# A change to a kernel

A Trainium2 kernel in Tile. Each change is traced through the code before it is run; then its result is given, and at the end why.

## The inputs

From the reference program:

~~~python
D_MODEL = 1024
BATCH = 1
SEQ = 256
DEPTH = 1
GRID_W = 64
CTX_LEN = 256
MLA_HEADS = 8
MLA_NOPE = 64
MLA_ROPE = 32
MLA_QK = MLA_NOPE + MLA_ROPE
MLA_V = 64
Q_LORA = 384
KV_LORA = 256
NA_HEADS = 8
NA_DIM = 64
NA_WIN_H = 8
NA_WIN_W = 16
MIX_WIDTH = MLA_HEADS * MLA_V + NA_HEADS * NA_DIM
Q_COLS = Q_LORA + NA_HEADS * NA_DIM
KV_COLS = KV_LORA + MLA_ROPE + 2 * NA_HEADS * NA_DIM
N_GROUPS = 4
EXPERTS_PER_GROUP = 4
N_EXPERTS = N_GROUPS * EXPERTS_PER_GROUP
TOP_K_IN_GROUP = 2
D_EXPERT = 512
Q_BLOCK = 128
ROPE_THETA = 10000.0
NORM_EPS = 1e-6
MASK_VALUE = -1e30
CHUNK = 64
D_MIX = D_MODEL
HEAD_DIM = 64
N_HEADS_A = 8
N_HEADS_B = 8
D_A = N_HEADS_A * HEAD_DIM
D_B = N_HEADS_B * HEAD_DIM
SG_BLOCK = 128
D_FF = 2816
CONV_W = 3
EPS = 1e-6
D_IN = 2 * D_A + 3 * D_B + N_HEADS_B
_drawn_inputs = setup_inputs
def setup_inputs(seed=0):
    out = dict(first_inputs(seed))
    for name, value in second_inputs(seed + 1).items():
        if name != "x":
            out[name + "_2"] = value
    return out
def setup_inputs(seed=0):
    import zlib
    import numpy as np
    out = dict(_drawn_inputs(seed))
    spreads = {}
    factors = {'b_mod': 2.728,
     'norm_attn_g': 8.0,
     'norm_ffn_g': 4.956,
     'q_a_norm_g': 8.0,
     'kv_a_norm_g': 8.0,
     'na_rel_bias': 4.467,
     'b_router_group': 8.0,
     'b_router_expert': 8.0,
     'norm_mix_g_2': 3.508,
     'sg_ln_g_2': 7.938,
     'norm_ffn_g_2': 11.191,
     'b_conv_2': 22.955,
     'norm_final_g_2': 21.554,
     'sg_b_2': 3.254}
    for name, (base, spread) in spreads.items():
        noise = np.random.default_rng([zlib.crc32(name.encode()), seed]).standard_normal(out[name].shape)
        drawn = base * np.exp(spread * noise) if base else spread * noise
        out[name] = __import__('jax').numpy.asarray(drawn.astype(out[name].dtype))
    for name, factor in factors.items():
        out[name] = (out[name] * factor).astype(out[name].dtype)
    return out
~~~

## The kernel

This version passes the check below. Parts that the changes do not touch are left out, as marked.

~~~python
import math
from contextlib import ExitStack
import numpy as np
import concourse.bass as bass
import concourse.tile as tile
from concourse import mybir
F32 = mybir.dt.float32
F32R = mybir.dt.float32r
I32 = mybir.dt.int32
AF = mybir.ActivationFunctionType
OP = mybir.AluOpType
AX = mybir.AxisListType
PSUM = bass.MemoryType.PSUM
P = 128
D = 1024
KD = 8
T = 256
# ... lines 18 to 20 left out
CAP = 64
# ... lines 22 to 24 left out
class Cols:
    def __init__(self):
        self.at, self.parts, self.n = {}, [], 0
    def add(self, name, a):
        a = np.asarray(a)
        if a.shape[0] < P:
            a = np.concatenate([a, np.zeros((P - a.shape[0],) + a.shape[1:], a.dtype)])
        a = a.reshape(P, -1)
        self.at[name] = (self.n, self.n + a.shape[1])
        self.parts.append(a)
        self.n += a.shape[1]
    def array(self):
        return np.ascontiguousarray(np.concatenate(self.parts, axis=1))
def _consts():
    c, ca, cz = Cols(), Cols(), Cols()
    f = np.float32
    c.add("ident", np.eye(P, dtype=f))
    t = np.arange(P)
    c.add("sel", (t[:, None] % 32 == np.arange(2)[None, :]).astype(f))
    c.add("before", (t[:, None] < t[None, :]).astype(f))
    s = np.arange(T)
    cz.add("upto0", (t[:, None] <= s[None, :]).astype(f))
    cz.add("upto1", (t[:, None] + P <= s[None, :]).astype(f))
    cz.add("causal", np.where(t[None, :] <= t[:, None], 0.0, NEG).astype(f))
    cz.add("pick", -(t[:, None] % 32 == np.arange(8)[None, :]).astype(f))
    q = np.arange(P) % 64
    k = np.arange(64)
    st = np.clip(q - 8, 0, 48)
    ok = (k[None, :] >= st[:, None]) & (k[None, :] < st[:, None] + 16)
    ca.add("win", np.where(ok, 0.0, NEG).astype(f))
    half = 16
    inv = (f(10000.0) ** (-np.arange(0, half, 2, dtype=f) / f(half))).astype(f)
    pos = np.arange(T)
    ang = np.concatenate([(pos // 64).astype(f)[:, None] * inv, (pos % 64).astype(f)[:, None] * inv], axis=1)
    cos, sin = np.cos(ang).astype(f), np.sin(ang).astype(f)
    ca.add("cos", cos.reshape(2, P, 16).transpose(1, 0, 2))
# ... lines 61 to 66 stand in the diff
    v = np.asarray(v).reshape(-1, P)
    return v.T
def _mmaj(w):
    k, m = w.shape[0] // P, w.shape[1] // P
    a = w.reshape(k, P, m, P).transpose(2, 1, 0, 3).reshape(m, P, k * P)
# ... lines 72 to 77 left out
def _pad(a):
    return np.concatenate([a, np.zeros((P, 2048 - a.shape[1]), a.dtype)], axis=1)[None]
# ... lines 80 to 91 left out
PRE_LAG = 2
DECAY_AT = ['', '', 't', 'c', '', 'd0', 'd4', '']
WARM_Z = 8
NORM_AT = (0, 2)
ATTEND = ['d2 s0 g1 g0 s1', 'd6 g2 g3', 's2', 's3', '', '', '', '']
# ... lines 97 to 103 stand in the diff
         "B6 C5 B7 A7 C6 C7")
MANUAL = {mybir.EngineType.PE}
WPB = 2
RAW = 4
BIG = 13
def layout(i):
    g = {k: np.asarray(v) for k, v in i.items()}
# ... lines 111 to 116 stand in the diff
    v.add("b_mod", _col(g["b_mod"][0]))
    for n in ("norm_attn_g", "q_a_norm_g", "norm_ffn_g", "kv_a_norm_g", "norm_mix_g_2", "norm_ffn_g_2"):
        v.add(n, _col(g[n][0]))
    v.add("final_norm_g", _col(g["final_norm_g"]))
# ... lines 121 to 124 left out
    br = np.concatenate([g["b_router_group"][0], g["b_router_expert"][0]])
    v.add("b_router", np.broadcast_to(br, (P, 20)))
# ... lines 127 to 129 left out
    out["vec"] = v.array()
    VEC_AT.update(v.at)
    out["xT"] = np.ascontiguousarray(g["x"][0].T.reshape(KD, P, T).transpose(1, 0, 2))
    out["cT"] = np.ascontiguousarray(g["ctx"][0].T.reshape(KD, P, T).transpose(1, 0, 2))
# ... lines 134 to 136 left out
    out["wmod"] = np.ascontiguousarray(np.concatenate([m1, m23], axis=0))
# ... lines 138 to 145 left out
        _pad(np.concatenate([q2, kr2], axis=1)),
# ... lines 147 to 155 left out
    out["wA"] = np.ascontiguousarray(np.concatenate(wa, axis=0))
    rb = np.pad(g["na_rel_bias"][0][:, 4:11].transpose(1, 0, 2), ((0, 0), (0, 0), (48, BW - 48 - 31)))
    out["relb"] = np.tile(rb.reshape(1, -1), (64, 1))
    we = np.empty((NE, 6, P, 2048), np.float32)
# ... lines 160 to 162 left out
    out["wE"] = we
# ... lines 164 to 174 left out
    ]
    out["wC"] = np.ascontiguousarray(np.concatenate(wc, axis=0))
    out["sgw"] = np.ascontiguousarray(g["sg_w_2"][0].transpose(2, 0, 1))
    out["sgb"] = np.ascontiguousarray(g["sg_b_2"][0])
# ... lines 179 to 185 stand in the diff
    mm = nc.tensor.matmul
    dbg = dbg or {}
    def dump(name, ap):
        if name in dbg:
            nc.sync.dma_start(dbg[name], ap)
    with ExitStack() as top:
        def pool(st, name, bufs=1, side="left", **kw):
            return st.enter_context(tc.tile_pool(name=name, bufs=bufs, side=side, reuse_waits="tile", **kw))
        cp = pool(top, "cp")
        pool(top, "gapW").tile([P, 16], F32, name="gapW")
        wp = pool(top, "wp", bufs=WPB)
        pool(top, "gapH").tile([P, 16], F32, name="gapH")
        ho = pool(top, "ho")
        rawp = pool(top, "rawp", bufs=RAW, side="right")
        psp = top.enter_context(tc.tile_pool(name="psp", bufs=8, space=PSUM))
        top.enter_context(tc.manual_schedule(engines=MANUAL))
        X = cp.tile([P, KD, T], F32, name="X")
        V = cp.tile([P, vec.shape[1]], F32, name="V")
        C = cp.tile([P, consts.shape[1]], F32, name="C")
        vcut, ccut = vat["norm_attn_g"][1], cat["sel"][1]
        nc.sync.dma_start(V[:, :vcut], vec[:, :vcut])
        nc.sync.dma_start(X, xT)
        nc.gpsimd.dma_start(C[:, :ccut], consts[:, :ccut])
# ... lines 209 to 211 left out
        def warm(func, after_):
            follow(nc.scalar.activation(junk, eps, func), after_)
# ... lines 214 to 220 left out
        def cst(name):
            a, b = cat[name]
            return C[:, a:b]
        ident = cst("ident")
# ... lines 225 to 233 left out
        after = [None]
        hold = []
        def follow(d, e):
            tc.add_manual_dep(d.ins, e.ins.name, order_only, reason="first things first")
# ... lines 238 to 242 left out
        def pieces(n, cuts):
            return [(n * i // cuts, n * (i + 1) // cuts) for i in range(cuts)]
        def load(src, n=2048, pl=None, cuts=1):
            t = (pl or rawp).tile([P, 2048], F32, name=nm_("raw"), tag="raw")
            for a, b in pieces(n, cuts):
                queue(nc.sync.dma_start(t[:, a:b], src[:, a:b]))
            return t
        splitpools = [wp]
        turn = [0]
        def split(src, n=2048, pl=None):
            return halves(load(src, n, pl), n)
        def halves(raw, n=2048, slots=None, step=1024, on=None):
            out = []
            for a in range(0, n, step):
                b = min(a + step, n)
                if slots is None:
                    pl = splitpools[turn[0] % len(splitpools)]
                    turn[0] += 1
                    hl = pl.tile([P, 2048], F32R, name=nm_("w"), tag="w")
                else:
                    hl = slots.tile([P, 2048], F32R, name=nm_("whl"), tag="raw")
                h, l = hl[:, :1024], hl[:, 1024:]
                hc = nc.scalar.copy(h[:, : b - a], raw[:, a:b])
                after[0] = (on or nc.vector).tensor_sub(l[:, : b - a], raw[:, a:b], h[:, : b - a])
                if hold:
# ... lines 268 to 270 left out
                    follow(hc, g[0])
                    follow(after[0], g[1])
                out.append((h, l))
            return out
        def pairhl(name):
            return (ho.tile([P, KD, T], F32R, name=name + "H", tag="tH"), ho.tile([P, KD, T], F32R, name=name + "L", tag="tL"))
# ... lines 277 to 281 left out
        def moe_chunk(i):
            p, r = divmod(i, 12)
            return wE[2 * p + r % 2, r // 2]
        def square_sum(acc_, m, src, pl, tag):
            if m == 0:
                nc.scalar.activation(acc_, src, AF.Square)
            else:
                sq = pl.tile([P, acc_.shape[-1]], F32, name=nm_("sq"), tag=tag)
                return nc.scalar.activation(sq, src, AF.Square), nc.vector.tensor_add(acc_, acc_, sq)
        def rstd_cols(sums, n, col):
# ... lines 292 to 295 left out
            return nc.scalar.activation(col, pc[:, :nb], AF.Sqrt, bias=eps, scale=1.0 / n), nc.vector.reciprocal(col, col)
        def spread(col):
            nb = col.shape[-1]
            pb = bank()
            for b in range(nb):
                mm(pb[:, b * P:(b + 1) * P], col[:, b:b + 1].to_broadcast([P, P]), ident, start=True, stop=True)
            return pb
        sr = ExitStack()
        with ExitStack() as sa:
            ap = pool(sa, "ap")
            big = pool(sr, "big", bufs=BIG, side="right")
            def bigt(shape, name, dt=F32):
                n = int(np.prod(shape[1:]))
                t = big.tile([P, 2048], dt, name=name, tag="raw")
                t = t[:shape[0], :n]
                if len(shape) == 3:
                    return t.rearrange("p (a b) -> p a b", a=shape[1])
                if len(shape) == 4:
                    return t.rearrange("p (a b c) -> p a b c", a=shape[1], b=shape[2])
                return t
# ... lines 316 to 349 left out
            with ExitStack() as sp:
# ... lines 351 to 376 left out
                col = pp.tile([P, 4], F32, name="colA")
# ... lines 378 to 397 left out
                def gemv(c):
                    raw = mraw[c] if c in mraw else load(wmod[c])
# ... lines 400 to 422 left out
                def ready_w(group):
                    c = {"A": 0, "B": 3, "C": 4}[group]
                    raw = wraw[c] if c in wraw else load(wA[c])
# ... lines 426 to 548 left out
            lexp = [None]
# ... lines 550 to 553 left out
                pt = ar.tile([P, 512], F32, name=nm_("P"), tag="P", bufs=LEAD + 1)
# ... lines 555 to 558 left out
            class Unit:
# ... lines 560 to 579 left out
                def turn(self):
                    pt = bank()
                    for kb in range(4):
                        nc.tensor.transpose(pt[:, kb * P:(kb + 1) * P], self.p[:, kb * P:(kb + 1) * P], ident)
                    self.pS = ar.tile([P, 512], F32, name=nm_("pS"), tag="pS", bufs=4)
                    nc.scalar.copy(self.pS, pt)
            def values(ua, ub):
                pair, b, na = ua.pair, ua.b, ua.na
                tb = slice(b * P, (b + 1) * P)
# ... lines 589 to 597 left out
            def attend(na, fills, every, extra):
# ... lines 599 to 604 left out
                for i, u in enumerate(us):
# ... lines 606 to 627 left out
            def ukv_v(b):
                ps = bank()
                tb = slice(b * P, (b + 1) * P)
# ... lines 631 to 635 left out
            def uq(g):
                ws_ = halves(load(wA[10 + g], 1152), 1152, step=768)
                for b in range(2):
                    pqs[b, g] = bank()
                    tb = slice(b * P, (b + 1) * P)
# ... lines 641 to 646 left out
            def uq_rope(b, g):
                cb = cs[:, b:b + 1].to_broadcast([P, 4, 16])
                sb_ = sn[:, b:b + 1].to_broadcast([P, 4, 16])
                qt = ar.tile([P, 4, 96], F32, name=nm_("qt"), tag="qt", bufs=2)
# ... lines 651 to 653 left out
                for lo, ca, cb_, op in ((64, cb, sb_, OP.subtract), (80, sb_, cb, OP.add)):
                    ta = ar.tile([P, 4, 16], F32, name=nm_("ta"), tag="ta", bufs=1)
                    tb_ = ar.tile([P, 4, 16], F32, name=nm_("tb"), tag="tb", bufs=1)
# ... lines 657 to 661 left out
            def uq_turn(b, g):
                pt = bank()
                for j in range(4):
                    nc.tensor.transpose(pt[:96, j * P:(j + 1) * P], qts[b, g][:, j], ident)
                gates.append(nc.scalar.activation(QM[:, 4 * g:4 * g + 4, b * P:(b + 1) * P], pt[:96].rearrange("p (j t) -> p j t", j=4), AF.Copy,
                                                  scale=96 ** -0.5))
            ukv = []
            def fill(what):
                for w in what.split():
# ... lines 671 to 677 left out
                    else:
                        if not ukv:
                            ukv.extend(split(wA[9]))
# ... lines 681 to 694 left out
            bigB = [None]
# ... lines 696 to 698 left out
            def moe_next():
                i = moe_q[0]
                moe_q[0] += 1
                n = i - len(KIND)
# ... lines 703 to 709 stand in the diff
                    tc.add_manual_dep(d.ins, (used[n] if n >= 0 else moe_gate[0]).ins.name, complete, reason="prefetch")
                return t
            w_raw = {c: load(wA[c]) for c in (12, 13)}
            w_raw.update({c: load(wA[c]) for c in (14, 15)})
            ws = {}
            def w_out_tile(c0, ks, m, then=None):
# ... lines 716 to 719 left out
                for i, k in enumerate(ks):
                    s = slice((m % 2) * 512 + i * P, (m % 2) * 512 + (i + 1) * P)
                    mm3(ps[:, :T], (h[:, s], l[:, s]), (oH[:, k], oL[:, k]), i == 0, i == 3)
                nc.vector.scalar_tensor_tensor(X[:, m], ps[:, :T], mod2[:, m:m + 1], X[:, m], op0=OP.mult, op1=OP.add)
# ... lines 724 to 734 left out
        sb = ExitStack()
        bp = pool(sb, "bp")
        br = pool(sb, "br", bufs=2)
        bigB.append(pool(sb, "bigB", bufs=3))
# ... lines 739 to 744 stand in the diff
        ws[14], ws[15] = halves(w_raw[14]), halves(w_raw[15], slots=bigB[-1])
        wr = vv("w_router").rearrange("p (k n) -> p k n", n=20)
        wrG = sgt[:, 0:160].rearrange("p (k n) -> p k n", n=20)
        nc.vector.tensor_mul(wrG, wr, G2.unsqueeze(2).to_broadcast([P, KD, 20]))
        wrS = sgt[:, 160:320].rearrange("p (k n) -> p k n", n=20)
        nc.vector.tensor_mul(wrS, wr, mod2[:, 8:16].unsqueeze(2).to_broadcast([P, KD, 20]))
# ... lines 751 to 753 left out
        tks = {}
        acc2 = mix[:, 0:T]
        sqs = [mix[:, T:2 * T], mix[:, 2 * T:3 * T]]
# ... lines 757 to 778 left out
        for g in range(2):
            for b in range(2):
                tks[g, b] = bank()
                for k in range(4):
                    nc.tensor.transpose(tks[g, b][:, k * P:(k + 1) * P], X[:, 4 * g + k, b * P:(b + 1) * P], ident)
        ready.extend(moe_next() for _ in range(len(KIND) - moe_q[0]))
        dump("x1", X)
        with sb:
            def small(shape, name, dt=F32):
                return bp.tile([P] + shape, dt, name=name)
            def bc(ap_, n):
                return ap_.unsqueeze(len(ap_.shape)).to_broadcast(list(ap_.shape) + [n])
            col = small([2], "colB")
            for b in range(2):
                sq_ = nc.scalar.activation(col[:, b:b + 1], lgs[b][:, 32:33], AF.Sqrt, bias=eps, scale=1.0 / D)
            warm(AF.Exp, sq_)
            nc.vector.reciprocal(col, col)
            L, ex = [sgt[:, o:o + 40].rearrange("p (b g j) -> p b g j", b=2, j=4) for o in (320, 360)]
            for b in range(2):
                nc.vector.scalar_tensor_tensor(L[:, b].rearrange("p g j -> p (g j)"), lgs[b][:, 0:20], col[:, b:b + 1], lg0, op0=OP.mult, op1=OP.add)
            gF = vv("final_norm_g")
            nc.vector.tensor_mul(gFM, gF, vv("norm_mix_g_2"))
            prio = cst("prio").rearrange("p (b g j) -> p b g j", b=2, j=4)
            mx_ = small([2, 5], "mx_")
# ... lines 803 to 812 stand in the diff
            oh = small([2, 5, 4], "oh")
            nc.vector.tensor_tensor(oh, e1, bc(mx_, 4), op=OP.is_equal)
            d2 = small([2, 5, 4], "d2")
            nc.vector.scalar_tensor_tensor(d2, oh, NEG, L, op0=OP.mult, op1=OP.add)
            mx2 = small([2, 5], "mx2")
            nc.vector.tensor_reduce(mx2, d2, axis=AX.X, op=OP.max)
            nc.vector.tensor_tensor(e1, d2, bc(mx2, 4), op=OP.is_equal)
            nc.vector.tensor_mul(e1, e1, prio)
            nc.vector.tensor_reduce(mx2, e1, axis=AX.X, op=OP.max)
            nc.vector.tensor_tensor(e1, e1, bc(mx2, 4), op=OP.is_equal)
# ... lines 823 to 825 left out
            sel = small([2, 4, 4], "sel")
            nc.vector.tensor_mul(sel, top, bc(goh, 4))
            self_ = sel.rearrange("p b g j -> p (b g j)")
            sel = sel.rearrange("p b g j -> p b (g j)")
            rk = bank()
            mm(rk[:, 0:32], cst("before"), self_, start=True, stop=False)
            mm(rk[:, 16:32], ones, sel[:, 0], start=False, stop=True)
            place = small([2, 16], "place")
            nc.vector.scalar_tensor_tensor(place, sel, -1000.0, rk[:, 0:32].rearrange("p (b n) -> p b n", b=2), op0=OP.mult, op1=OP.add)
# ... lines 835 to 847 stand in the diff
            nc.vector.tensor_reduce(den[:, :, 0:1], ex[:, :, 0:1], axis=AX.X, op=OP.add)
            nc.vector.reciprocal(den, den)
            cw = small([2, 4], "cw")
# ... lines 851 to 857 stand in the diff
                mm(rk2[:, 0:16], ones, sel[:, 1], start=False, stop=True)
                most = small([1], "most")
                nc.vector.tensor_reduce(most, rk2[:, 0:16], axis=AX.X, op=OP.max)
                nc.vector.tensor_copy(mosti, most)
                over = d2.rearrange("p b g j -> p (b g j)")[:, :32].rearrange("p (b n) -> p b n", b=2)
                nc.vector.scalar_tensor_tensor(over, place, float(CAP) - 1000.0, comb, op0=OP.is_ge, op1=OP.mult)
                ovT = sgt[:16, :T]
                ot = bank()
                for b in range(2):
                    nc.tensor.transpose(ot[:16, b * P:(b + 1) * P], over[:, b], ident)
                nc.vector.tensor_copy(ovT, ot[:16, :T])
                nc.gpsimd.dma_start(ovD, ovT)
                dump("comb", comb)
            mosti = small([1], "mosti", I32)
            ovD = tc.dram_tile([16, T], F32, name="ovD")
            pend = None
            def combine(yH, yL, ST, then=None):
                for m in range(KD):
# ... lines 876 to 878 left out
                    mm(o, yH[:, m * P:(m + 1) * P], ST, start=True, stop=False)
                    mm(o, yL[:, m * P:(m + 1) * P], ST, start=False, stop=True)
                    if m % 2 == 1:
                        for mi in (m - 1, m):
                            e = nc.vector.scalar_tensor_tensor(X[:, mi], ps[:, (mi % 2) * T:(mi % 2 + 1) * T], mod2[:, 24 + mi:25 + mi], X[:, mi],
                                                               op0=OP.mult, op1=OP.add)
# ... lines 885 to 893 left out
            YY = bigt([P, 2, D], "YY", F32R)
            yH, yL = YY[:, 0], YY[:, 1]
            def affine(dst, src, k, on_vector):
                if on_vector:
                    nc.vector.tensor_scalar(dst, src, G2[:, k:k + 1], mod2[:, 8 + k:9 + k], op0=OP.mult, op1=OP.add)
                else:
                    nc.scalar.activation(dst, src, AF.Identity, scale=G2[:, k:k + 1], bias=mod2[:, 8 + k:9 + k])
# ... lines 901 to 910 stand in the diff
            for p in range(8):
                def pairmm(ps, c0):
                    for hf in range(2):
                        wa, wb = next_pair()
                        for kk in range(4):
                            k = 4 * hf + kk
                            s = slice(kk * 512, (kk + 1) * 512)
                            la = mm(ps[0:64], XE[:, k, 0:64], wa[:, s], start=k == 0, stop=k == KD - 1)
                            lb = mm(ps[64:128], XE[:, k, 64:128], wb[:, s], start=k == 0, stop=k == KD - 1)
                        freed(la, lb)
                if p == 1:
                    late_routing()
                pg = bank()
# ... lines 924 to 937 stand in the diff
                pairmm(pu, 2)
                if 0 < p < 7:
                    combine(*pend)
                sg = sgt
                nc.scalar.activation(sg, pg, AF.Silu)
                hd = sgt.rearrange("p (f t) -> p f t", f=4)
                for hf in range(2):
                    o = slice(hf * 256, hf * 256 + 256)
                    nc.vector.scalar_tensor_tensor(sg[:, o], sg[:, o], wt, pu[:, o], op0=OP.mult, op1=OP.mult)
                for hf in range(2):
                    o = slice(hf * 256, hf * 256 + 256)
                    pt = bank()[:, :256]
                    for i in range(2):
                        nc.tensor.transpose(pt[:, i * P:(i + 1) * P], hd[:, 2 * hf + i], ident)
                    nc.scalar.copy(sg[:, o], pt)
                if p < 7:
                    slots_of(p + 1)
                    gather(p + 1)
                pd = [bank(), bank()]
                for hf in range(2):
                    wa, wb = next_pair()
                    for ff in range(2):
                        f = 2 * hf + ff
                        for n in range(2):
                            s = slice(ff * D + n * 512, ff * D + (n + 1) * 512)
# ... lines 963 to 965 left out
                for n in range(2):
                    o = slice(n * 512, (n + 1) * 512)
                    ylast = (nc.scalar.copy(yH[:, o], pd[n]), nc.vector.tensor_sub(yL[:, o], pd[n], yH[:, o]))
                pend = (yH, yL, ST)
                if p == 2:
                    n_most = nc.values_load(mosti[0:1, 0:1], min_val=0, max_val=T)
                if p == 6:
                    last[0] = None
# ... lines 974 to 983 stand in the diff
                        with tc.For_i(0, NE, 1) as e:
                            nc.gpsimd.dma_start(cr, ovD[bass.ds(e, 1)].to_broadcast([P, T]))
                            def dload(c):
                                t = fw[c % 2]
                                nc.sync.dma_start(t, wE[bass.ds(e, 1), c].rearrange("o p n -> p (o n)"))
                                return t
                            wg = [dload(0), dload(1)]
                            for f in range(4):
                                pg = bank()
                                for k in range(KD):
                                    s = slice((k % 4) * 512 + f * P, (k % 4) * 512 + (f + 1) * P)
# ... lines 995 to 997 left out
                            for f in range(4):
                                pu = bank()
                                for k in range(KD):
                                    s = slice((k % 4) * 512 + f * P, (k % 4) * 512 + (f + 1) * P)
# ... lines 1002 to 1005 left out
                            for m in range(KD):
                                ps = bank()
                                for f in range(4):
                                    s = slice((f % 2) * D + m * P, (f % 2) * D + (m + 1) * P)
                                    mm(ps[:, :T], wd[f // 2][:, s], hid[:, f], start=f == 0, stop=f == 3)
                                nc.vector.scalar_tensor_tensor(X[:, m], ps[:, :T], mod2[:, 24 + m:25 + m], X[:, m], op0=OP.mult, op1=OP.add)
            hH, hL = pairhl("z")
            pre = []
            raw0 = load(wC[0], cuts=2)
            hlast = list(ylast)
            def pre_high(i):
                hl = wp.tile([P, 2048], F32R, name=nm_("w"), tag="w")
                pre.append((hl[:, :1024], hl[:, 1024:]))
                return nc.scalar.copy(pre[i][0], raw0[:, i * 1024:(i + 1) * 1024])
            def pre_low(i, on):
                return on.tensor_sub(pre[i][1], raw0[:, i * 1024:(i + 1) * 1024], pre[i][0])
            def operands(k, e):
                if k in PRE_AT:
                    follow(pre_high(PRE_AT.index(k)), hlast[0])
                follow(e, hlast[1])
                hlast[0] = nc.scalar.activation(hH[:, k], X[:, k], AF.Copy, scale=gFM[:, k:k + 1])
# ... lines 1027 to 1031 left out
            for i, on in enumerate((nc.vector, nc.gpsimd)):
                low = pre_low(i, on)
                if i == 0:
                    follow(low, hlast[1])
                    hlast[1] = low
            for k in range(KD):
                if k in ON_POOL:
                    xg = sqs[ON_POOL.index(k) % 2]
                    nc.gpsimd.tensor_mul(xg, X[:, k], gFM[:, k:k + 1].to_broadcast([P, T]))
                    nc.gpsimd.tensor_sub(hL[:, k], xg, hH[:, k])
                else:
                    d = nc.vector.scalar_tensor_tensor(hL[:, k], X[:, k], gFM[:, k:k + 1], hH[:, k], op0=OP.mult, op1=OP.subtract)
                    follow(d, hlast[1])
# ... lines 1045 to 1049 left out
        with ExitStack() as sc:
            rawC = pool(sc, "rawC", bufs=2, side="right")
            wpC = pool(sc, "wpC", bufs=2, side="right")
            splitpools[:] = [wpC, wpC, wp, wp]
# ... lines 1054 to 1056 left out
            cr = pool(mst, "cr1", bufs=2)
            seq = [rawp, rawp, rawC, rawp, rawp, rawC]
            wq = [0]
            def csplit(i):
# ... lines 1061 to 1063 left out
                return split(wC[i], pl=seq[wq[0] % 6])
            def proj2_pair(wa, wb, lag):
                ps = [bank(), bank()]
                for _, i, k in sorted([(k, 0, k) for k in range(KD)] + [(k + lag, 1, k) for k in range(KD)]):
                    h, l = (wa, wb)[i]
                    s = slice(k * P, (k + 1) * P)
# ... lines 1070 to 1077 left out
            def proj2(hl):
                ps = bank()
                h, l = hl
                for k in range(KD):
                    s = slice(k * P, (k + 1) * P)
                    mm3(ps[:, :T], (h[:, s], l[:, s]), (hH[:, k], hL[:, k]), k == 0, k == KD - 1)
                return ps
            def tokproj(c0, meanwhile={}):
                pw = [bank(), bank()]
                for c in range(2):
                    ch = csplit(c0 + c)
                    for kk in range(4):
                        k = 4 * c + kk
                        h, l = ch[kk // 2]
                        s = slice((kk % 2) * 512, (kk % 2 + 1) * 512)
                        for b in range(2):
                            tb = slice(b * P, (b + 1) * P)
# ... lines 1095 to 1099 left out
            nc.gpsimd.dma_start(lnr, sgln[0:1].to_broadcast([P, 512]))
            sbr = mx.tile([P, 4, P], F32, name="sbr")
            sbv = sgb.rearrange("(j two) t -> two j t", two=2)
            for r in range(2):
                nc.gpsimd.dma_start(sbr[64 * r:64 * r + 64], sbv[r:r + 1].to_broadcast([64, 4, P]))
            sw = mx.tile([P, 8, P], F32, name="sw")
            nc.gpsimd.dma_start(sw, sgw)
            nc.gpsimd.memset(sw[64:128, :, 0:64], 0.0)
            CZ = mx.tile([P, constsZ.shape[1]], F32, name="CZ")
            nc.gpsimd.dma_start(CZ, constsZ)
# ... lines 1110 to 1120 left out
            def squares(k):
                sq = acc2 if k == 0 else dec.rearrange("p a b -> p (a b)")[:, (k % 6) * 512:(k % 6 + 1) * 512].rearrange("p (a b) -> p a b", a=2)
                nc.scalar.activation(sq[:, 0], X[:, k], AF.Square)
                nc.scalar.activation(sq[:, 1], X[:, k], AF.Square, scale=gF[:, k:k + 1])
# ... lines 1125 to 1133 left out
            for k in range(KD):
                s = slice(k * 8, (k + 1) * 8)
# ... lines 1136 to 1140 left out
            def norms():
# ... lines 1142 to 1145 left out
                nc.vector.tensor_scalar(r1c, pc[:, 0:2], 1.0 / D, EPS, op0=OP.mult, op1=OP.add)
# ... lines 1147 to 1208 left out
            def gate_tok(pw):
                for b in range(2):
                    nc.scalar.activation(va[:, b * 8:(b + 1) * 8].rearrange("p g d -> p (g d)"), pw[b], AF.Gelu,
                                         scale=rzc[:, b:b + 1])
                st = mx.tile([P, 16], F32, name="st")
# ... lines 1214 to 1301 left out
            for b in range(2):
                nc.scalar.activation(vb[:, b], pw[b], AF.Copy, scale=rzc[:, b:b + 1])
            wt = csplit(10) + csplit(11)
            pss = [bank() for _ in range(4)]
            def w_out_part(i, part):
                h, l = wt[i]
                for k in range(4 * part, 4 * part + 4):
                    s = slice(k * P, (k + 1) * P)
# ... lines 1310 to 1315 left out
            for k in range(KD):
                nc.vector.scalar_tensor_tensor(X[:, k], X[:, k], gF[:, k:k + 1], r1, op0=OP.mult, op1=OP.mult)
# ... lines 1318 to 1321 left out
            for c in range(0, 4, 2):
                if c:
                    wt = csplit(10 + c) + csplit(11 + c)
                    pss = [bank() for _ in range(4)]
                for i in range(4):
# ... lines 1327 to 1331 left out
                    flast = (nc.scalar.activation(fH[:, m], X[:, m], AF.Copy, scale=gN[:, m:m + 1]),
                             nc.vector.scalar_tensor_tensor(fL[:, m], X[:, m], gN[:, m:m + 1], fH[:, m], op0=OP.mult, op1=OP.subtract))
# ... lines 1334 to 1339 left out
            for k in range(KD):
                for b in range(2):
                    mm(yo[b][k // 4][:, (k % 4) * P:(k % 4 + 1) * P], X[:, k, b * P:(b + 1) * P], ident, start=k % 4 == 0, stop=False)
# ... lines 1343 to 1345 left out
            sq_ = nc.scalar.activation(colD, pc[:, 0:2], AF.Sqrt, bias=eps, scale=1.0 / D)
# ... lines 1347 to 1350 left out
            cr = pool(sc, "cr2", bufs=2)
            pool(sc, "gapD").tile([P, 16], F32, name="gapD")
            wpD = pool(sc, "wpD", bufs=4)
            hH, hL = fH, fL
            rD = cc.tile([P, T], F32, name="rD")
            gfr = cc.tile([P, D], F32, name="gfr")
            nc.gpsimd.dma_start(gfr, gfin[0:1].to_broadcast([P, D]))
            wcv = vv("w_conv").rearrange("p (j n) -> p j n", j=3)
            bcv = vv("b_conv")
            def ff_up(i):
# ... lines 1361 to 1366 left out
                for v, ps in enumerate(pss):
                    n = i + NF * v
                    a = cr.tile([P, T], F32, name=f"a{i}{v}", tag="a", bufs=6)
                    t = cr.tile([P, T], F32, name=f"t{i}{v}", tag="t", bufs=4)
                    nc.vector.tensor_mul(t, ps[:, :T], rD)
                    nc.scalar.activation(a, t, AF.Identity, bias=bcv[:, n:n + 1], scale=wcv[:, 2, n:n + 1])
                    nc.vector.scalar_tensor_tensor(a[:, 1:], t[:, 0:T - 1], wcv[:, 1, n:n + 1], a[:, 1:], op0=OP.mult, op1=OP.add)
                    nc.vector.scalar_tensor_tensor(a[:, 2:], t[:, 0:T - 2], wcv[:, 0, n:n + 1], a[:, 2:], op0=OP.mult, op1=OP.add)
# ... lines 1375 to 1379 left out
                mH = cr.tile([P, T], F32R, name=f"mH{i}", tag="mH", bufs=3)
                mL = cr.tile([P, T], F32R, name=f"mL{i}", tag="mL", bufs=3)
# ... lines 1382 to 1384 left out
            def ff_down(i, m):
# ... lines 1386 to 1388 left out
                for b in range(2):
                    tb = slice(b * P, (b + 1) * P)
                    for n in range(2):
                        s = slice(n * 512, (n + 1) * 512)
# ... lines 1393 to 1406 left out
            for b in range(2):
                s2 = cr.tile([P, 2], F32, name=f"s2{b}", tag="s2")
                sm = cr.tile([P, 1], F32, name=f"sm{b}", tag="sm")
                yt = cr.tile([P, D], F32, name=f"yt{b}", tag="yt")
                for n in range(2):
                    o = slice(n * 512, (n + 1) * 512)
                    sq = cr.tile([P, 512], F32, name=f"fsq{b}{n}", tag="fsq")
                    d = nc.scalar.activation(sq, yo[b][n], AF.Square, accum_out=s2[:, n:n + 1])
                    if b:
                        follow(d, root)
                    scaled = nc.vector.tensor_mul(yt[:, o], yo[b][n], gfr[:, o])
                follow(scaled, nc.vector.tensor_add(sm, s2[:, 0:1], s2[:, 1:2]))
                root = nc.scalar.activation(sm, sm, AF.Sqrt, bias=eps, scale=1.0 / D)
                nc.vector.reciprocal(sm, sm)
                nc.vector.tensor_scalar(yt[:, 0:512], yt[:, 0:512], sm, None, op0=OP.mult)
                nc.sync.dma_start(out[b * P:(b + 1) * P, 0:512], yt[:, 0:512])
# ... lines 1423 to 1429 stand in the diff
    arrays = layout(inputs)
    nc = _bacc.Bacc("TRN2", target_bir_lowering=False, num_devices=1)
    args, feed = {}, {}
    for name in _INS:
        feed[f"in_{name}"] = arrays[name]
        args[name] = nc.dram_tensor(f"in_{name}", arrays[name].shape, F32, kind="ExternalInput").ap()
    args["out"] = nc.dram_tensor("out_0", (T, D), F32, kind="ExternalOutput").ap()
    with tile.TileContext(nc, **TCARGS) as tc:
        build(tc, **args)
    r = _run(nc, [feed], core_ids=[0])
    return r.results[0]["out_0"].reshape(1, T, D)
~~~

## The check

Each version is built for the chip and then run in the instruction-level simulator with its race detector on. The run must end, and the outputs must be finite and agree with the reference within bounds. A version can fail by a data race, a semaphore race, a deadlock, NaN or inf, wrong values, a read of memory that it has not written, or a refusal by the build. The simulator fills memory that was never written with NaN and refuses most reads of bytes that still belong to an earlier tile. Tile gives a tile its slot at its first write; tiles of one tag take their slots in the order in which the code first writes them, while other ready work may be reordered; a deadlock over slots is found when the kernel is built.

## Change 1, to the kernel above

~~~diff
--- before.py
+++ after.py
@@ -61,6 +61,7 @@
     ca.add("sin", sin.reshape(2, P, 16).transpose(1, 0, 2))
     ca.add("ropeT", np.concatenate([cos.T, cos.T, -sin.T, sin.T], axis=0))
     c.add("slot", np.broadcast_to(np.arange(CAP, dtype=f) - f(1000.0), (P, CAP)))
+    c.add("tok", 1.0 + t[:, None] + P * np.arange(2, dtype=f)[None, :])
     c.add("prio", np.broadcast_to(np.array([4, 3, 2, 1], f), (P, 10, 4)))
     return c, ca, cz
 def _col(v):
@@ -97,7 +98,7 @@
 LAG = 2
 DELAY_FROM = NF - 2
 LASTCUT = 94
-KIND = [1] * 9 + [0, 0, 1, 0, 0, 2, 2, 2, 3, 3, 4, 1]
+KIND = [1] * 9 + [0, 0, 1, 0, 0, 2, 2, 2, 3, 3, 1]
 FIRST = "m0 w0 m1 w3"
 WARM = 5
 EARLY = ("pA g0 r0 s0 c0 h0 g1 c1 h1 A0 g2 A1 c2 h2 pB g3 B0 B1 c3 h3 A2 B2 pC g4 C0 C1 B3 c4 g5 h4 A3 C2 A4 c5 h5 B4 C3 g6 A5 c6 g7 h6 B5 C4 l0 A6 c7 h7 "
@@ -111,6 +112,7 @@
     out = {}
     for n, c in zip(("consts", "constsA", "constsZ"), _consts()):
         out[n] = c.array()
+    out["tokr"] = np.ascontiguousarray(np.broadcast_to(1.0 + np.arange(T, dtype=np.float32), (P, T)))
     v = Cols()
     cc = np.stack([g["c"][0], g["c_ctx"]], axis=-1)
     v.add("cond", cc.reshape(KD, P, 2).transpose(1, 0, 2))
@@ -179,7 +181,7 @@
     out["sgln"] = np.ascontiguousarray(g["sg_ln_g_2"][0].reshape(1, 512))
     out["gfin"] = np.ascontiguousarray(g["norm_final_g_2"].reshape(1, D))
     return out
-def build(tc, xT, cT, consts, constsA, constsZ, vec, wmod, wA, relb, wE, wC, sgw, sgb, sgln, gfin, out, dbg=None):
+def build(tc, xT, cT, consts, constsA, constsZ, tokr, vec, wmod, wA, relb, wE, wC, sgw, sgb, sgln, gfin, out, dbg=None):
     nc = tc.nc
     vat = VEC_AT
     cat, catA, catZ = [c.at for c in _consts()]
@@ -703,7 +705,7 @@
                 kind = KIND[i % len(KIND)]
                 if kind == 0:
                     return load(moe_chunk(i), cuts=2 if i >= LASTCUT else 1)
-                pl, tag = {1: (big, "raw"), 2: (bigB[-1], "raw"), 3: (wp, "w"), 4: (ho, "tL")}[kind]
+                pl, tag = {1: (big, "raw"), 2: (bigB[-1], "raw"), 3: (wp, "w")}[kind]
                 t = pl.tile([P, 2048], F32, name=nm_("raw"), tag=tag)
                 for a, b in pieces(2048, 2 if i >= LASTCUT else 1):
                     d = queue(nc.sync.dma_start(t[:, a:b], moe_chunk(i)[:, a:b]))
@@ -739,6 +741,8 @@
         mix = bigt([P, 2048], "mix")
         XE = mix[:, :KD * P].rearrange("p (k s) -> p k s", k=KD)
         sgt = mix[:, 1024:1536]
+        tokrow = mix[:, 1792:2048]
+        nc.gpsimd.dma_start(tokrow, tokr)
         warm(AF.Sqrt, lexp[0])
         G2 = bp.tile([P, KD], F32, name="G2")
         nc.vector.scalar_tensor_tensor(G2, mod2[:, 16:24], 1.0, vv("norm_ffn_g"), op0=OP.add, op1=OP.mult)
@@ -803,10 +807,11 @@
             nc.vector.tensor_reduce(mx_, L, axis=AX.X, op=OP.max)
             nc.vector.tensor_sub(L, L, bc(mx_, 4))
             lexp[0] = nc.scalar.activation(ex, L, AF.Exp)
-            hT = ho.tile([P, 2, D], F32, name="hT", tag="tH")
+            hTH = ho.tile([P, 2, D], F32R, name="hTH", tag="tH")
+            hTL = ho.tile([P, 2, D], F32R, name="hTL", tag="tL")
             for g in range(2):
                 for b in range(2):
-                    follow(nc.scalar.activation(hT[:, b, g * 512:(g + 1) * 512], tks[g, b], AF.Copy, scale=col[:, b:b + 1]), lexp[0])
+                    follow(nc.scalar.activation(hTH[:, b, g * 512:(g + 1) * 512], tks[g, b], AF.Copy, scale=col[:, b:b + 1]), lexp[0])
             e1 = small([2, 5, 4], "e1")
             nc.vector.scalar_tensor_tensor(e1, L, 0.0, prio, op0=OP.is_ge, op1=OP.mult)
             nc.vector.tensor_reduce(mx_, e1, axis=AX.X, op=OP.max)
@@ -835,13 +840,22 @@
             slot = cst("slot")
             SS = {}
             def slots_of(p):
-                SS[p] = mix[:, 1536 + p % 2 * 256:1792 + p % 2 * 256].rearrange("p (b e s) -> p b e s", b=2, e=2)
+                st = mix[:, 1536:1792]
+                SS[p] = st.rearrange("p (b s) -> p b s", b=2), st.bitcast(F32R).rearrange("p (b s) -> p b s", b=2)
                 for b in range(2):
-                    nc.vector.tensor_tensor(SS[p][:, b], bc(place[:, b, 2 * p:2 * p + 2], CAP),
-                                            slot.unsqueeze(1).to_broadcast([P, 2, CAP]), op=OP.is_equal)
-                SS[p] = SS[p].rearrange("p b e s -> p b (e s)")
-            slots_of(0)
-            comb = small([2, 4, 4], "comb")
+                    d = nc.vector.tensor_tensor(SS[p][1][:, b].rearrange("p (e s) -> p e s", e=2), bc(place[:, b, 2 * p:2 * p + 2], CAP),
+                                                slot.unsqueeze(1).to_broadcast([P, 2, CAP]), op=OP.is_equal)
+                return d
+            placed = slots_of(0)
+            for g in range(2):
+                for b in range(2):
+                    o = slice(g * 512, (g + 1) * 512)
+                    placed_ = nc.vector.scalar_tensor_tensor(hTL[:, b, o], tks[g, b], col[:, b:b + 1], hTH[:, b, o], op0=OP.mult, op1=OP.subtract)
+                    follow(placed_, placed)
+                    placed = placed_
+            cb = small([2, 17], "cb")
+            nc.gpsimd.tensor_copy(cb[:, :, 16:17], cst("tok").unsqueeze(2))
+            comb = cb[:, :, 0:16].rearrange("p b (g j) -> p b g j", j=4)
             nc.vector.tensor_mul(comb, exe, top)
             den = small([2, 5], "den")
             nc.vector.tensor_reduce(den[:, :, 1:5], comb, axis=AX.X, op=OP.add)
@@ -851,7 +865,7 @@
             nc.vector.tensor_mul(cw, den[:, :, 1:5], goh)
             nc.vector.tensor_mul(cw, cw, den[:, :, 0:1].to_broadcast([P, 2, 4]))
             nc.vector.tensor_mul(comb, comb, bc(cw, 4))
-            comb = comb.rearrange("p b g j -> p b (g j)")
+            comb = cb[:, :, 0:16]
             def late_routing():
                 rk2 = bank()
                 mm(rk2[:, 0:16], ones, sel[:, 0], start=True, stop=False)
@@ -901,10 +915,11 @@
             def gather(p):
                 for g in range(2):
                     ps = bank()
-                    for k in range(4):
-                        for b in range(2):
-                            d = (4 * g + k) * P
-                            mm(ps[:, k * P:(k + 1) * P], hT[:, b, d:d + P], SS[p][:, b], start=b == 0, stop=b == 1)
+                    for i, ht in enumerate((hTH, hTL)):
+                        for k in range(4):
+                            for b in range(2):
+                                d = (4 * g + k) * P
+                                mm(ps[:, k * P:(k + 1) * P], ht[:, b, d:d + P], SS[p][1][:, b], start=i + k + b == 0, stop=i + k + b == 5)
                     for k in range(4):
                         affine(XE[:, 4 * g + k], ps[:, k * P:(k + 1) * P], 4 * g + k, k % 2)
             gather(0)
@@ -924,14 +939,14 @@
                 pairmm(pg, 0)
                 aux = bank()
                 for b in range(2):
-                    nc.tensor.transpose(aux[:, b * P:(b + 1) * P], SS[p][:, b], ident)
-                for b in range(2):
-                    mm(aux[:, 256:272], SS[p][:, b], comb[:, b], start=b == 0, stop=b == 1)
+                    mm(aux[:, 0:17], SS[p][0][:, b], cb[:, b], start=b == 0, stop=b == 1)
+                wt = br.tile([P, 2], F32, name=f"wt{p}", tag="wt")
+                nc.vector.tensor_copy(wt[0:64, 0:1], aux[0:64, 2 * p:2 * p + 1])
+                nc.vector.tensor_copy(wt[64:128, 0:1], aux[64:128, 2 * p + 1:2 * p + 2])
+                nc.vector.tensor_copy(wt[:, 1:2], aux[:, 16:17])
                 ST = br.tile([P, T], F32R, name=f"ST{p}", tag="ST")
-                nc.vector.tensor_copy(ST, aux[:, :T])
-                wt = br.tile([P, 1], F32, name=f"wt{p}", tag="wt")
-                nc.vector.tensor_copy(wt[0:64], aux[0:64, 256 + 2 * p:257 + 2 * p])
-                nc.vector.tensor_copy(wt[64:128], aux[64:128, 257 + 2 * p:258 + 2 * p])
+                nc.vector.tensor_scalar(ST, tokrow, wt[:, 1:2], None, op0=OP.is_equal)
+                wt = wt[:, 0:1]
                 pu = bank()
                 if p == 7:
                     combine(*pend)
@@ -974,10 +989,12 @@
                     with tc.If(n_most > CAP):
                         spare = [bigB[-1].tile([P, 2048], F32, name=f"spare{c}", tag="raw") for c in range(3)]
                         H2f, fw = spare[0].rearrange("p (k t) -> p k t", k=KD), spare[1:]
+                        hR = fw[0].rearrange("p (b d) -> p b d", b=2)
+                        nc.vector.tensor_add(hR, hTH, hTL)
                         for k in range(KD):
                             ps = bank()
                             for b in range(2):
-                                nc.tensor.transpose(ps[:, b * P:(b + 1) * P], hT[:, b, k * P:(k + 1) * P], ident)
+                                nc.tensor.transpose(ps[:, b * P:(b + 1) * P], hR[:, b, k * P:(k + 1) * P], ident)
                             affine(H2f[:, k], ps[:, :T], k, False)
                         hc = bigt([P, 5, T], "hc")
                         hid, cr = hc[:, 0:4], hc[:, 4]
@@ -1423,7 +1440,7 @@
                 nc.scalar.activation(yt[:, 512:], yt[:, 512:], AF.Copy, scale=sm)
                 nc.sync.dma_start(out[b * P:(b + 1) * P, 512:], yt[:, 512:])
 TCARGS = dict(schedule_with_timeline_sim=True)
-_INS = ["xT", "cT", "consts", "constsA", "constsZ", "vec", "wmod", "wA", "relb", "wE", "wC", "sgw", "sgb", "sgln", "gfin"]
+_INS = ["xT", "cT", "consts", "constsA", "constsZ", "tokr", "vec", "wmod", "wA", "relb", "wE", "wC", "sgw", "sgb", "sgln", "gfin"]
 def kernel(**inputs):
     import concourse.bacc as _bacc
     from concourse.bass_utils import run_bass_kernel_spmd as _run
~~~

### Trace

1. Hunks in order.
 - `tok` joins `consts` as two columns per partition.
 - `KIND` loses its 4, so its length goes from 21 to 20.
 - `tokr` is a new [128,256] input.
 - `moe_next` loses the `(ho, "tL")` target.
 - `mix[:, 1792:2048]` becomes `tokrow`, filled by a gpsimd DMA.
 - `hT` is split into `hTH` (tag `tH`) and `hTL` (tag `tL`), both F32R.
 - `slots_of` uses the single region 1536:1792, and `cb` [2,17] holds `comb` plus token numbers.
 - `gather` runs in F32R with one start per bank.
 - `aux` yields 17 columns, and `ST` is built by comparison.
 - The `tc.If` overflow path first sums `hTH + hTL` into `hR`.
 - `_INS` and `build` gain `tokr`.

2. `tok`: `1.0 + t[:, None]` is float64 because `t` is an integer array, so `c.array()` becomes float64 while the DRAM tensor is declared F32. All the values are exact in float32. Whether the runner converts the feed is not printed, so this remains an unresolved risk and no finding rests on it.

3. `tokr` has rows 1..256, is named in `_INS` and in `build`, and its DMA shape equals `mix[:, 1792:2048]`. The printed uses of `mix` are `XE` 0:1024, `sgt` 1024:1536, `acc2`/`sqs` 0:768 and SS 1536:1792. None overlaps `tokrow`. Lines 757 to 778 are left out.

4. `slots_of` with one region: does trip p+1 overwrite SS[p] too early? `gather(p)` and `aux` of p both read it earlier in the code than `slots_of(p + 1)`, and all accesses are to the one tile `mix`, which Tile orders. `ST` no longer comes from a transpose of SS, and `combine(*pend)` reads only `ST`. The write goes through the F32R view; the F32 view is only read.

5. `gather` flags: the start is at i=k=b=0 only. The stop at sum 5 is met only by i=1, k=3, b=1, since i=0 reaches at most 4. The Trainium skill's PSUM page states that the first matmul's flag clears the bits of the whole bank in the quadrants it writes, and that later matmuls overwrite where the bit is clear and add where it is set. The output covers 128 partitions, so columns k=1..3 overwrite at their first write, then add for b=1 and for `hTL`. The sum is right.

6. `hTL`: one PSUM input (`tks`), one SBUF input and a pointer scalar, which is legal. It reads `hTH`, so it follows the activation on the same bank. The four `tks` banks live longer, past `rk = bank()`. Four plus two `lgs` plus `rk` makes seven of eight even if each `lgs` has its own bank, and neither `rk` nor `place` needs `tks` released. `follow(placed_, placed)` runs forward along the vector chain, without a cycle.

7. `aux`: lhsT is [128 tokens,128 slots] and rhs is `cb[:, b]` with 17 columns, both F32. Column 16 gives a token number 1..256, or 0 for an empty slot, which matches nothing in `tokrow`. `ST[s,t]` is therefore the old transpose. The two `wt` weight columns are 2p and 2p+1, as before. `cb[:, :, 16:17]` is written by gpsimd before `aux`, and `comb` fills 0:16. `over` still receives [128,2,16].

8. `KIND` now. New indices: 0–8 are 1; 9,10 are 0; 11 is 1; 12,13 are 0; 14,15,16 are 2; 17,18 are 3; 19 is 1. Kind 1 still occurs 11 times, kind 2 three times for `bigB` with `bufs=3`, and kind 3 twice for `WPB = 2`. Each p consumes 12 chunks: p=0 takes 0–11, p=3 takes 36–47, p=6 takes 72–83, p=7 takes 84–95. A refill i waits for `used[i - 20]`, so reuse within a kind matches its slots.

9. The change in length moves the last chunks. Old, modulo 21: chunks 84–95 are indices 0–11, with kinds 1 and 0 only; the last `bigB` chunks were 77, 78, 79, all read inside p=6. New, modulo 20: 84–95 are indices 4–15, so chunks 94 and 95 are kind 2 and sit in `bigB`, to be read by the `pd` matmuls of p=7. Who else needs `bigB`?

10. `spare = [bigB[-1].tile([P, 2048], F32, name=f"spare{c}", tag="raw") for c in range(3)]` needs all three slots. Its place: by line numbers, `if p == 6:` is 972, `last[0] = None` is 973 and `with tc.If(n_most > CAP):` is 974, indented one level under `if p == 6:`. The overflow block is therefore traced inside trip 6, before any matmul of trip 7. It is built whether or not the branch is taken.

11. Are chunks 94 and 95 issued before that block? Their gates are `used[74]` and `used[75]`, the second pair of trip 6's `pairmm(pg, 0)`. `freed` and `next_pair` are in lines 885 to 893, left out. The printed 20-deep prefetch (`ready.extend(... len(KIND) - moe_q[0])`, then a wait on `used[n]`) fits a refill on freeing, under which both are requested early in trip 6. A refill delayed past the block is not excluded by printed lines, but it would defeat the prefetch.

12. Following the slots: 74, 75, 76 hold `bigB`; 94 takes the slot of 74 and 95 that of 75. `spare0` gets the slot of 76, freed in trip 6. `spare1` is `fw[0]`, first written by `nc.vector.tensor_add(hR, hTH, hTL)`, and must wait for chunk 94's or 95's release. That release is a PE matmul of trip 7. PE is in `MANUAL`, so its instructions keep program order, and the block's own transposes of `hR` precede trip 7. The transposes wait for `hR`, `hR` for the slot, and the slot for a matmul behind the transposes: a cycle.

13. The remaining pools: `hc` in `big` finds slots from 79–83, already read. `zH`/`zL` wait for `hTH`/`hTL`, whose last readers are `gather(7)` and the block, all earlier. `hR` has the right shape [128,2,1024]. `cb` and `C` grow by a few bytes.

14. Weighing: the arithmetic and flags hold. The float64 constants are a possible but uncertain objection. The slot cycle over `bigB`, caused by the 20-long `KIND` placing chunks 94 and 95 there while trip 6 asks for three spares, follows from the printed lines except for the time of the refill. The forecast is a deadlock over slots, found at build.

Verdict before the run: it deadlocks (chance of passing: 17 in 100).

### Result

The version deadlocked.

~~~text
DeadlockException: Deadlock detected!
Tile raw603_4020 (needed by I-4021, InstDMACopy from kernel.py::250) is waiting for a slot of tag 'raw' of pool 'rawp' (bufs=4); all of that tag's slots are held by raw548_3549, raw549_3559, raw552_3576, raw553_3578.
Tile spare1_3727 (needed by I-3725, BassTileConditionalBlock from kernel.py::989) is waiting for a slot of tag 'raw' of pool 'bigB' (bufs=3); only 2 of that tag's slots are held (by raw554_3588, raw555_3591), but this control-flow block can't start until as many are free as its body uses.
If the tiles on a line above must be live at the same time, raise bufs= for their tag or give some of them another tag.
  line 1454, in kernel: with tile.TileContext(nc, **TCARGS) as tc:
~~~

## Trying a fix

Steps 9 to 12 found it: `raw554_3588` and `raw555_3591` are chunks 94 and 95, and `spare1_3727` belongs to the block's three spares. Consecutive names put `raw548`, `raw549`, `raw552`, `raw553` at chunks 89, 90, 92, 93, so the `rawp` line likely only waits behind trip 7.

~~~diff
--- before.py
+++ after.py
@@ -988,5 +988,5 @@
                     last[0] = None
                     with tc.If(n_most > CAP):
-                        spare = [bigB[-1].tile([P, 2048], F32, name=f"spare{c}", tag="raw") for c in range(3)]
+                        spare = [bigt([P, 2048], f"spare{c}") for c in range(3)]
                         H2f, fw = spare[0].rearrange("p (k t) -> p k t", k=KD), spare[1:]
                         hR = fw[0].rearrange("p (b d) -> p b d", b=2)
~~~

At the block `big` holds `mix`, `YY` and chunks 84 to 88 and 91, eight of 13 slots. Three spares and `hc` make twelve. The old `KIND` put ten trip-7 chunks there, exactly 13 with `hc`, so another lasting tile is unlikely. The initial prefetch order stays untouched. The open risks are a `big` tile in left-out lines and the float64 `consts` of step 2, which the deadlock could have hidden. Chance of passing: 80 in 100.

The patched version was refused by the build.

~~~text
DOES NOT COMPILE: [INTERNAL_ERROR] [NCC_INLA001] Unhandled exception with message: === BIR verification failed ===
Reason: Instruction output is consumed by FP32r matmult I-2496 but is not rounded to FP32r
Instruction: I-2223
Opcode: DMACopy
Instruction Source: (DMACopy: I-2223)Source Kernel "kernel:"File "kernel.py",line 745
Output index: 0
Argument AP:
Access Pattern: [[2048,128],[1,256]]
Offset: 1792
Memory Location: {mix_2222}@SB<0,98272>(128x8192)#Internal DebugInfo: <mix_2222||[128, 2048]>
[cut]
~~~

### A second try, on top of the first

The first fault is gone: the slots were assigned. A second one, which it hid, now shows; the message is cut at its end. I-2223 is the `tokrow` DMA into `mix_2222`, offset 1792, 256 columns, with no F32R rounding. The change's `slots_of` makes 1536:1792 of `mix` an F32R operand, so I-2496 is likely a gather matmul. The columns are disjoint, so the refusal evidently goes by the whole tile, where `sgt` and `XE` are written as F32 too. The operand needs a tile with F32R writers only. Tag `ST` of `br` has the same size and can alternate: SS(p) ends at `aux` before ST(p) is written, and ST(p-1) ends at `combine` before SS(p+1). Step 2's float64 `tok` is cast as well.

~~~diff
--- before.py
+++ after.py
@@ -62,5 +62,5 @@
     ca.add("ropeT", np.concatenate([cos.T, cos.T, -sin.T, sin.T], axis=0))
     c.add("slot", np.broadcast_to(np.arange(CAP, dtype=f) - f(1000.0), (P, CAP)))
-    c.add("tok", 1.0 + t[:, None] + P * np.arange(2, dtype=f)[None, :])
+    c.add("tok", (1.0 + t[:, None] + P * np.arange(2, dtype=f)[None, :]).astype(f))
     c.add("prio", np.broadcast_to(np.array([4, 3, 2, 1], f), (P, 10, 4)))
     return c, ca, cz
@@ -841,6 +841,6 @@
             SS = {}
             def slots_of(p):
-                st = mix[:, 1536:1792]
-                SS[p] = st.rearrange("p (b s) -> p b s", b=2), st.bitcast(F32R).rearrange("p (b s) -> p b s", b=2)
+                st = br.tile([P, T], F32R, name=f"SS{p}", tag="ST")[:, :]
+                SS[p] = st.bitcast(F32).rearrange("p (b s) -> p b s", b=2), st.rearrange("p (b s) -> p b s", b=2)
                 for b in range(2):
                     d = nc.vector.tensor_tensor(SS[p][1][:, b].rearrange("p (e s) -> p e s", e=2), bc(place[:, b, 2 * p:2 * p + 2], CAP),
~~~

No F32R matmul reads `mix` any more, and the new tile is written only by the F32R `is_equal`. Tag `ST` keeps `bufs=2`, so no space is added; ST(p-1) and SS(p) fill it until `aux` frees SS(p), and every release precedes the next need in matmul order. The remaining risks are another unrounded operand behind the cut message, a `combine` detail in left-out lines, and numerical bounds not yet tested. Chance of passing: 80 in 100.

The patched version passed the check.

The run confirms the repair: with the spares in `big` and the gather operand in its own tile, the version builds and passes. It was not run on a chip. The first patch cures the slot fault. In the refused version the gather operand's own bytes were already written through the F32R view, so the second patch gives that operand a tile that the build accepts and leaves its values as they were. Tag `ST` now serves two purposes: SS(p+1) waits for `combine` of ST(p-1). In the first try the chunk numbers of the `rawp` tiles are right, but consecutive names do not give them: 548 to 555 are eight names for the seven chunks 89 to 95. The zeros of `KIND` modulo 20 give 89, 90, 92 and 93. That the refusal goes by whole tiles fits the run; the `tok` cast was not tested alone.

## Why change 1 failed

The deciding rule is the message's: this control-flow block can't start until as many slots of tag `raw` of `bigB` are free as its body uses. Before the change, chunks 84–95 had indices 0–11, kinds 0 and 1 only, and the last kind-2 chunks, 77–79, were read within trip 6; that protected the passing kernel. With 20 entries, chunks 94 and 95 are of kind 2 and hold two of the three `bigB` slots at the block in trip 6, which needs all three. Their readers are matmuls of trip 7, behind the block in PE's program order, so neither side can go first.

The second fault is a rule of the build's verification: what a DMA from a kernel input writes and an FP32r matmul consumes must be written rounded to FP32r. The change read part of `mix` as F32R and filled another part by a plain F32 DMA. The bytes are disjoint, so the refusal evidently looks at the whole tile. Before the change `hT` and the slot masks were F32 and the gather was an F32 matmul, so nothing in `mix` came under that rule.

On a chip. The build stops while the instructions are being ordered, so no program exists and nothing reaches a chip.

The trace in hindsight. The forecast was right about the first fault. Steps 9 to 12 decided it: kinds recounted modulo 20, three spares against `bufs=3`, and readers in trip 7. One detail is false: step 12, "`spare0` gets the slot of 76". The message counts only two slots held, so no spare has one; the whole block waits at its start, not at the `tensor_add`.

Step 11 rested on left-out lines about the refill time; two `bigB` slots held at the block settle it. Step 4 looked at the order of accesses to `mix` and at which view is written, and step 3 at overlaps; neither asked whether the F32 DMA beside an F32R operand would be accepted. The build refused it once the deadlock was gone. Step 2's float64 `tok`: the patched version casts it.

To carry over. When the length of a cyclic slot list changes, recompute modulo the new length which pool holds each chunk of the last trips, and compare that with any control-flow block that claims the same pool's slots before those chunks are read. When part of a tile becomes an F32R matmul operand, look at every writer of that tile, or give the operand its own.
